# A change to a kernel

A Trainium2 kernel in raw Bass. Each change is traced through the code before it is run; then its result is given, and at the end why.

## The inputs

From the reference program:

~~~python
D_MODEL = 1024
BATCH = 1
SEQ = 512
DEPTH = 2
DEC_BATCH = 1
DEC_SEQ = 32
PAST_LEN = 1024
CHUNK = 64
N_EVEN = (DEPTH + 1) // 2
N_ODD = DEPTH // 2
D_A = D_MODEL // 2
D_B = D_MODEL // 2
CONV_A_WIDTH = 31
POOL_WINDOWS = (2, 4, 8, 16)
N_POOL_GROUPS = len(POOL_WINDOWS)
D_POOL_GROUP = D_B // N_POOL_GROUPS
POOL_BUF = max(POOL_WINDOWS) - 1
D_IN_EVEN = 2 * D_A + D_B
D_C = D_MODEL
CONV_C_WIDTH = 3
PEER_HEADS = 8
PEER_NKEYS = 128
PEER_EXPERTS = PEER_NKEYS * PEER_NKEYS
PEER_TOPK = 16
PEER_DQ = 256
PEER_DHALF = PEER_DQ // 2
PEER_BLOCK = 128
N_MOD = 6
EPS = 1e-6
kernel_name = 'hybrid_conv_pool_peer_stream_step'
~~~

The reference program's inputs, by name, type and shape:

~~~text
x_prompt: float32 [1, 512, 1024]
x_sample: float32 [1, 32, 1024]
state_conv_a: float32 [1, 1, 30, 512]
state_pool_b: float32 [1, 1, 15, 512]
state_conv_c: float32 [1, 1, 2, 1024]
c_prompt: float32 [1, 1024]
c_sample: float32 [1, 1024]
norm_mix_g: float32 [2, 1024]
norm_ffn_g: float32 [2, 1024]
w_ada: float32 [2, 1024, 6144]
b_ada: float32 [2, 6144]
w_in_even: float32 [1, 1024, 1536]
dw_a: float32 [1, 31, 512]
db_a: float32 [1, 512]
ln_a_g: float32 [1, 512]
ln_a_b: float32 [1, 512]
w_pool: float32 [1, 4, 128, 128]
pool_scale: float32 [1, 512]
w_out_even: float32 [1, 1024, 1024]
w_in_odd: float32 [1, 1024, 3072]
dw_c: float32 [1, 3, 1024]
w_out_odd: float32 [1, 1024, 1024]
peer_wq: float32 [2, 1024, 2048]
peer_k1: float32 [2, 8, 128, 128]
peer_k2: float32 [2, 8, 128, 128]
peer_u: float32 [2, 16384, 1024]
peer_v: float32 [2, 16384, 1024]
final_g: float32 [1024]
~~~

## The kernel

This version passes the check below. Parts that the changes do not touch are left out, as marked.

~~~python
from contextlib import ExitStack, contextmanager
import numpy as np
import concourse.bass as bass
from concourse import mybir
ALU = mybir.AluOpType
ACT = mybir.ActivationFunctionType
AX = mybir.AxisListType
F32 = mybir.dt.float32
F16 = mybir.dt.float16
U32 = mybir.dt.uint32
P = 128
D = 1024
KD = D // P
LAYERS = 2
NP_, NS_ = 512, 32
T = NP_ + NS_
# ... lines 17 to 19 left out
KA = DA // P
# ... lines 21 to 23 left out
HEADS, NKEYS, TOPK = 8, 128, 16
# ... lines 25 to 29 left out
PAIRS = 4
U_SCALE, W_SCALE = 32.0, 16.0
GROUPS = NKEYS // 4
BODIES = GROUPS // 2
AHEAD = GROUPS
SUB = 8
# ... lines 36 to 47 stand in the diff
EARLY = 4
FIRST_SLOTS = (0, 2, 1, 3)
# ... lines 50 to 57 left out
ODD_ORDER = (2, 3, 4, 5, 0, 1)
EA_PAD, EB_PAD, EC_PAD = WA - 1, PB, WC - 1
EA_W, EB_W, EC_W = T + 2 * EA_PAD, T + 2 * EB_PAD, T + 2 * EC_PAD
# ... lines 61 to 71 left out
    def at(self, ahead=0):
# ... lines 73 to 92 left out
class Walk:
# ... lines 94 to 97 left out
        (self.act if reader == "act" else self.dve).n += n
        return self.use.n - 1
# ... lines 100 to 111 stand in the diff
    for tile in ROUTE:
        for i in range(SPAN[tile]):
            for j in range(4):
                block[m, j] = n
# ... lines 116 to 133 left out
TURN_NO = {_t: ROUTE.index(_t) + 1 for _t in ROUTE}
# ... lines 135 to 147 left out
def place(u):
    return PAIR_OF[u]
# ... lines 150 to 166 left out
FIRST_USES = POOL_AT + KA + 1
def _schedule():
    use = act = 0
    pairs = [u % (PAIRS - 1) for u in range(FIRST_USES)]
# ... lines 171 to 197 left out
def build(nc, xT, vectors, state_a, state_b, state_c, w_pool, keys, whole_w, split_w, U, V,
          out_y, out_ap, out_as, out_bp, out_bs, out_cp, out_cs, gates_dram, act_dram, x_dram):
    with ExitStack() as ctx:
        def sb(name, shape, dt=F32):
            return ctx.enter_context(nc.sbuf_tensor(name, shape, dt))
        def sem(name):
            return ctx.enter_context(nc.semaphore(name))
        X = sb("X", [P, KD, T])
        H = sb("H", [P, KD, T])
        ACCF = sb("ACC", [P, KD * T])
        ACC = ACCF[:, :].rearrange("p (k t) -> p k t", k=KD)
# ... lines 209 to 214 left out
        ident = sb("ident", [P, P])
        iota = sb("iota", [P, TOPK])
        pairs = sb("pairs", [P, P, 2], F16)
        mod = sb("mod", [P, LAYERS, 6 * KD, 2])
        scale = sb("scale", [P, LAYERS, 2, KD, 2])
        stat = sb("stat", [P, 3, T])
# ... lines 221 to 227 stand in the diff
            v = arena[:, at:at + n]
            if dt is not F32:
                v = v.bitcast(dt)
            names = "abcd"[:len(shape)]
            if len(shape) > 1:
                sizes = {k: s for k, s in zip(names, shape)}
                v = v.rearrange(f"p ({' '.join(names)}) -> p {' '.join(names)}", **sizes)
            return v
# ... lines 236 to 244 left out
        EA = part(0, KA, EA_W)
        EB = part(2416, KA, EB_W)
        CONV = part(4712, KA, EB_W)
# ... lines 248 to 250 left out
        PT = part(12448, 2, KA, EB_W)
        ada_at = [part(7008, SLOT), part(12448, SLOT), ring[:, 1, :], ring[:, 3, :],
                  H[:, :, :].rearrange("p k t -> p (k t)")[:, 0:SLOT], ring[:, 1, :], ring[:, 0, :]]
        taps = [home[:, i * P:(i + 1) * P] for home, n in (
            (part(17040, 8 * P), 8), (early[:, 1464:1464 + 4 * P], 4), (part(11104, 2 * P), 2), (taps_home, 2)) for i in range(n)]
        BG = part(0, KD, T)
# ... lines 257 to 268 stand in the diff
        ZT = part(8704 + QBUF * T, 4, NKEYS)
        QS = part(8704 + QBUF * T + 4 * NKEYS, NQ, NS_)
        V16 = arena[:, 14848:15872].rearrange("p (t h j k) -> p t h j k", t=4, h=HEADS, j=2)
        V5 = part(15872, 2, 2, TOPK)
# ... lines 273 to 289 left out
        GG = small[:, 400:528].rearrange("p (h k) -> p h k", h=HEADS)
        P8 = small[:, 528:656].bitcast(U32).rearrange("p (h k) -> p h k", h=HEADS)
        KEYS = small[:, 656:912].rearrange("p (j n) -> p j n", j=2)
        stage = ACCF[:, 0:4096].rearrange("p (s g t e) -> p s g t e", s=2, g=BODIES, t=BATCH)
        HM = [a.bitcast(F16).rearrange("p (s k t) -> p s k t", s=2, k=KD) for a in (ACCF[:, :], part(8768, KD * T))]
        X16 = X[:, :, :].rearrange("p k t -> p (k t)").bitcast(F16).rearrange("p (k n) -> p k n", k=KD)
        def h16(k, h, s):
# ... lines 297 to 305 stand in the diff
        vec_in, x_in, state_in, pool_in, keys_in = (sem(x) for x in "vec_in x_in state_in pool_in keys_in".split())
        mm_done = sem("mm_done")
        act_read = sem("act_read")
        dve_read = sem("dve_read")
        consts_made, pads_made, c_in = sem("consts_made"), sem("pads_made"), sem("c_in")
        ada_in = [sem(f"ada_in{i}") for i in range(7)]
        early_high, early_split = sem("early_high"), sem("early_split")
        rows_done, rows_read, turn_done, turn_read = (sem(x) for x in "rows_done rows_read turn_done turn_read".split())
        pooled, z_made, z_high = sem("pooled"), sem("z_made"), sem("z_high")
        c_sigmoid, cact_ready, mod_ready = sem("c_sigmoid"), sem("cact_ready"), sem("mod_ready")
        sq_ready, std_ready, xn_ready, h_ready = (sem(x) for x in "sq_ready std_ready xn_ready h_ready".split())
        glu_ready, conv_ready, centered, ln_sig, z_ready = (
            sem(x) for x in "glu_ready conv_ready centered ln_sig z_ready".split())
        shifted, exped, gates_ready = sem("shifted"), sem("exped"), sem("gates_ready")
        hot_ready, keys_found = sem("hot_ready"), sem("keys_found")
        g_written = [sem(f"g_written{i}") for i in range(2)]
        raw_in = [sem(f"raw_in{i}") for i in range(2)]
        high_made = [sem(f"high_made{i}") for i in range(2)]
        split = [sem(f"split{i}") for i in range(2)]
        act_stored = [sem(f"act_stored{i}") for i in range(2)]
        act_in = [sem(f"act_in{i}") for i in range(2)]
        x_stored, x_back = sem("x_stored"), sem("x_back")
        hm_high, hm_split = sem("hm_high"), sem("hm_split")
        h_high, h_split, wf_ready, w_high = sem("h_high"), sem("h_split"), sem("wf_ready"), sem("w_high")
# ... lines 330 to 336 stand in the diff
        g_in, w_ready = sem("g_in"), sem("w_ready")
        dve_step, pool_step, y_ready, y_out, state_out = (sem(x) for x in "dve_step pool_step y_ready y_out state_out".split())
        SEG = ((0, NP_, 0), (NP_, T, 1))
        mod_at = {"sh1": 0, "sc1": 1, "g1": 2, "sh2": 3, "sc2": 4, "g2": 5}
        CONSTS = 5
        MID = NP_ // 2
        COLS = (slice(0, MID), slice(MID, T))
        HALF_SEG = (((0, MID, 0),), ((MID, NP_, 0), (NP_, T, 1)))
        PASSES = ((0, 0), (0, 1), (1, 0))
        def ps(u, n=T):
            return PS[:, place(u), 0:n]
        def ps_row(u):
            return PS[:, place(u), AT_PS:AT_PS + T]
# ... lines 350 to 356 stand in the diff
            def load_ada(s):
                i, before = ada_buffer(s)
                if before is not None:
                    sp.wait_ge(rows_done, before + 1)
                sp.dma_start(ada_at[i], whole_w[s]).then_inc(ada_in[i], 16)
            def load_raw(lane, src, n):
                if n is not None:
                    sp.wait_ge(split[lane], n)
                sp.dma_start(raw[lane], src).then_inc(raw_in[lane], 16)
            def group_of(source, l, group):
                return source[l, group] if isinstance(group, int) else \
                    source[l, bass.ds(group, 1)].rearrange("o p n -> (o p) n")
# ... lines 369 to 375 stand in the diff
                        if n == 2:
                            load_raw(0, split_w[0], None)
                        load_ada(s)
                    sp.wait_ge(rows_done, FIRST_SLOTS.index(1) + 1)
# ... lines 380 to 383 left out
                    sp.wait_ge(hm_split, KD)
                    load_ada(EARLY + 2)
                    sp.wait_ge(split[1], 1)
# ... lines 387 to 401 left out
                else:
                    for i in range(IN_SLOTS[1] + 4):
                        if i < IN_SLOTS[1]:
                            src = split_w[7 + ODD_ORDER[i]]
                        elif i < IN_SLOTS[1] + 2:
                            src = whole_w[2 * ADA_SLOTS + 2 + i - IN_SLOTS[1]]
                        else:
                            src = split_w[7 + i - 2]
                        load_raw(i % 2, src, BEFORE[0][i % 2] + GROUPS + i // 2)
                    q_slot = 7 + IN_SLOTS[1] + 2
                sp.dma_start(keyT[:, :, :], keys[l]).then_inc(keys_in, 16)
                for h in range(2):
                    sp.wait_ge(dve_read, RESIDUAL[l][h])
                    sp.dma_start(x_dram.rearrange("p (k t) -> p k t", k=KD)[:, :, COLS[h]], X[:, :, COLS[h]]).then_inc(x_stored, 16)
                for lane in range(2):
# ... lines 417 to 422 stand in the diff
                    load_raw(lane, ahead_of, BEFORE[l][lane] + m // 2 + 1)
                def store_act(m):
                    sp.wait_ge(act_read, U_ACT[l] + BLOCK_AT[m, 3] + 1)
                    sp.dma_start(act_dram[:, m, :], ahead[:, m % 2, :, :].rearrange("p j t -> p (j t)")).then_inc(
                        act_stored[m % 2], 16)
# ... lines 428 to 434 stand in the diff
                    for i in range(SPAN[tile]):
                        u_turn(m)
# ... lines 437 to 442 left out
                for m in range(GROUPS - 2, GROUPS):
                    u_turn(m)
                    if m == GROUPS - 2:
                        for s in range(2):
                            sp.wait_ge(g_written[s], 16 * (l + 1) * NBATCH // 2)
# ... lines 448 to 457 stand in the diff
                sp.wait_ge(mm_done, U_USE[l] + U_USES)
                sp.dma_start(X[:, :, :].rearrange("p k t -> p (k t)"), x_dram).then_inc(x_back, 16)
                def next_g(body):
# ... lines 461 to 479 stand in the diff
                v_turn(BODIES - 2)
            for h in range(2):
                for i in range(4):
                    sp.wait_ge(y_ready, KD * h + 2 * i + 2)
                    sp.dma_start(out_y[:, 2 * i:2 * i + 2, COLS[h]], H[:, 2 * i:2 * i + 2, COLS[h]]).then_inc(y_out, 16)
            sp.wait_ge(y_out, 16 * 8)
            sp.wait_ge(state_out, 16 * 6)
        @block.tensor
        def _(pe):
# ... lines 489 to 503 left out
            def project(u, i, h, ks, start, stop, ready=None):
                for k in ks:
                    if ready is not None:
                        ready(k)
                    for c in range(2):
                        at = k * 512 + (2 * i + c) % 4 * P
                        for n, (pw, ph) in enumerate(PASSES):
                            mm = pe.matmul(ps_pair(u, h)[:, c, :], parts[i // 2][:, pw, at:at + P], Z16[:, ph, k, COLS[h]],
# ... lines 512 to 602 left out
            def queries(l):
# ... lines 604 to 607 left out
                for c in range(4, NQ):
# ... lines 609 to 612 left out
                    for k in range(KD):
                        for n, (pw, ph) in enumerate(PASSES):
                            for half in range(2):
                                mm = pe.matmul(ps_row(u)[:, COLS[half]], parts[lane][:, pw, k * 512 + c % 4 * P:k * 512 + (c % 4 + 1) * P],
# ... lines 617 to 622 left out
            def scores(l, c):
                u = begin("act")
                pe.wait_ge(act_read, Q_ACT[l] + QUERY_AT[c] + 1)
                for t in range(4):
                    mm = pe.matmul(PS[:, place(u), t * P:(t + 1) * P], QT[:, c % QBUF, t * P:(t + 1) * P], keyT[:, c, :],
                                   start=True, stop=True)
                mm.then_inc(mm_done, 1)
            def sample_scores(l):
                u = begin("act")
                pe.wait_ge(act_read, Q_ACT[l] + QUERY_AT[NQ - 1] + 1)
                for x in range(4):
                    for g in range(4):
                        c, at = 4 * g + x, g * NS_
# ... lines 636 to 647 stand in the diff
                for k in range(KD):
                    for n, (pu, ph) in enumerate(PASSES):
                        for half in range(2):
# ... lines 651 to 663 stand in the diff
                    b, e = 4 * half + i // 2, i % 2
                    for n in range(2):
                        mm = pe.matmul(ps(u, 1024)[:, i * P:(i + 1) * P], E2[:, buf, b, :, e], G1[:, buf, n, b, :, e],
                                       start=(n == 0), stop=(n == 1))
                mm.then_inc(mm_done, 1)
            def expert_chunk(lane, grp, c, halves, first=False, last=False):
                i = c // 2
                for j in range(4):
                    if c == 0 and 0 in halves:
                        pe.wait_ge(w_ready, wts.at(j + 1))
# ... lines 674 to 680 stand in the diff
            def v_group(lane, first=False):
                pe.wait_ge(split[lane], lanes[lane].at(1))
                for c in range(KD):
                    mm = expert_chunk(lane, lane, c, range(2), first)
                mm.then_inc(v_done, 1)
                wts.n += 4
                lanes[lane].n += 1
            def last_v_group(l):
                split_ready(1)
                def pair(i, h):
                    u = w.take("dve")
                    for c in range(2):
                        mm = expert_chunk(1, 1, 2 * i + c, (h,), last=True)
                    mm.then_inc(mm_done, 1)
                    last[place(u)] = ("dve", w.dve.at())
                for i in range(4):
# ... lines 697 to 703 stand in the diff
                    half_sums(2 * l + 1, 1, begin("dve"))
                wts.n += 4
            for l in range(LAYERS):
                if l == 0:
# ... lines 708 to 712 left out
                    column_sums(begin("dve"), H, range(KD), KD, sq_ready, 1).then_inc(mm_done, 1)
# ... lines 714 to 759 left out
                    for n, k in enumerate((0, 1, 3, 2)):
# ... lines 761 to 764 left out
                        for a, b, s in SEG:
                            mm = pe.matmul(ps(u_sum)[:, a:b], ones[:, :], CONV[:, k, a + s * EA_PAD:b + s * EA_PAD],
# ... lines 767 to 781 left out
                else:
# ... lines 783 to 788 left out
                    for i in range(4):
                        if i % 2 == 0:
                            split_ready(i // 2)
                        project(begin("dve"), i, 0, range(KD), True, True,
                                lambda k: pe.wait_ge(z_ready, KA + k + 1)).then_inc(mm_done, 1)
# ... lines 794 to 796 left out
                for tile in ROUTE:
                    for i in range(SPAN[tile]):
                        lane = m % 2
                        pe.wait_ge(split[lane], lanes[lane].at(1))
# ... lines 801 to 807 stand in the diff
                                gate_step((FIRST_BATCH[tile] + s // 2) % 2, s % 2)
                        lanes[lane].n += 1
                        m += 1
                for m in range(GROUPS - 2, GROUPS):
                    lane = m % 2
                    pe.wait_ge(split[lane], lanes[lane].at(1))
# ... lines 814 to 823 left out
        def _(act):
            w, lanes, cast = Walk(), (Count(), Count()), Count()
            def next_use():
                act.wait_ge(mm_done, w.use.at(1))
                return w.take("act")
# ... lines 829 to 899 left out
            for l in range(LAYERS):
# ... lines 901 to 1052 left out
                act.copy(S5, PS[:, place(u), 0:512].rearrange("p (x n) -> p x n", x=4)).then_inc(act_read, 1)
                def gelu(dst):
                    u = next_use()
                    act.activation(dst, ps_row(u), ACT.Gelu_apprx_tanh,
                                   scale=1.0 / U_SCALE).then_inc(act_read, 1)
                def room(m):
# ... lines 1059 to 1065 stand in the diff
                    act.activation(GT, ps(u)[:, 2 * P:3 * P], ACT.Copy, scale=W_SCALE).then_inc(act_read, 1)
                def take_gates(n, half):
# ... lines 1068 to 1071 left out
                    act.copy(stage[:, n % 2, :, SUB * half:SUB * (half + 1), :],
                             ps(u, 1024).rearrange("p (t g e) -> p g t e", t=SUB, e=8)).then_inc(act_read, 1)
                m = 0
                for tile in ROUTE:
                    for i in range(SPAN[tile]):
                        room(m)
# ... lines 1078 to 1084 stand in the diff
                            for s in gate_steps(tile, i, j):
                                take_gates(FIRST_BATCH[tile] + s // 2, s % 2)
# ... lines 1087 to 1129 left out
        def _(pool):
            steps = 0
            def link(ins):
                nonlocal steps
                steps += 1
                ins.then_inc(pool_step, 1)
                pool.wait_ge(pool_step, steps)
# ... lines 1137 to 1151 left out
            for l in range(LAYERS):
                if l:
                    pool.wait_ge(w_ready, NKEYS + 2)
                    pool.memset(EC[:, :, 0:EC_PAD], 0.0).then_inc(pads_made, 1)
                    pool.dma_start(EC[:, :, EC_PAD + NP_:2 * EC_PAD + NP_], state_c).then_inc(c_in, 16)
# ... lines 1157 to 1176 stand in the diff
            carried = [0]
            def next_use():
                dve.wait_ge(mm_done, w.use.at(1))
                return w.take("dve")
            def link(ins):
                ins.then_inc(dve_step, 1)
                step.n += 1
                settle(dve_step, step.at())
# ... lines 1185 to 1196 left out
            def half_inverse_root(norm, h, meanwhile=None):
                t, u = COLS[h], next_use()
                dve.tensor_scalar(stat[:, 0, t], ps_pair(u, h)[:, 0, :], 1.0 / D, EPS, ALU.mult, ALU.add).then_inc(dve_read, 1)
                if meanwhile is not None:
                    meanwhile()
                dve.wait_ge(half_root, 2 * norm + h + 1)
                link(dve.tensor_tensor(stat[:, 1, t], stat[:, 0, t], stat[:, 2, t], ALU.mult))
                link(dve.tensor_tensor(stat[:, 1, t], stat[:, 1, t], stat[:, 2, t], ALU.mult))
                link(dve.tensor_scalar(stat[:, 1, t], stat[:, 1, t], -0.5, 1.5, ALU.mult, ALU.add))
                link(dve.tensor_tensor(stat[:, 2, t], stat[:, 1, t], stat[:, 2, t], ALU.mult))
            def half_norm(norm, h, dst, meanwhile=None):
                half_inverse_root(norm, h, meanwhile)
                t, made = COLS[h], (2 * norm + h) * KD
                for k in range(KD):
                    dve.tensor_tensor(H[:, k, t], X[:, k, t], stat[:, 2, t], ALU.mult).then_inc(half_xn, 1)
                if norm % 2 == 0:
                    dve.wait_ge(x_stored, 16 * (norm + h + 1))
                for k in range(KD):
                    dve.wait_ge(half_mod, made + k + 1)
                    dve.tensor_copy(dst(0, k), H[:, k, t]).then_inc(h_high, 1)
                    dve.wait_ge(h_high, made + k + 1)
                    dve.tensor_tensor(dst(1, k), H[:, k, t], dst(0, k), ALU.subtract).then_inc(h_split, 1)
# ... lines 1219 to 1263 left out
            for l in range(LAYERS):
# ... lines 1265 to 1501 left out
                    if c % 4 == 3:
                        low(c // 4 % 2, U_SCALE)
# ... lines 1504 to 1512 stand in the diff
                def candidates(best, n):
                    link(dve.tensor_tensor(CAND[:, 0:n, :].rearrange("p h (a b) -> p h a b", a=TOPK),
                                           best[:, :, 0, :].unsqueeze(3).to_broadcast(shape(n)),
                                           best[:, :, 1, :].unsqueeze(2).to_broadcast(shape(n)), ALU.add))
# ... lines 1517 to 1544 left out
                def normalize(tile, n):
                    dve.wait_ge(exped, l * len(ROUTE) + TURN_NO[tile])
                    link(dve.tensor_reduce(ZS[:, 0:n], GG[:, 0:n, :], AX.X, ALU.add))
                    link(dve.reciprocal(RZ[:, 0:n], ZS[:, 0:n]))
# ... lines 1549 to 1557 stand in the diff
                    link(dve.tensor_copy(ROW_I, by_1))
                    link(dve.tensor_scalar(ROW_I, ROW_I, 2, None, ALU.logical_shift_right))
                    link(dve.tensor_copy(PART_A, ROW_I))
                    link(dve.scalar_tensor_tensor(out=PART_A, in0=PART_A, scalar=508.0, in1=by_1, op0=ALU.mult, op1=ALU.add))
                    link(dve.scalar_tensor_tensor(out=PART_A, in0=by_2, scalar=4.0, in1=PART_A, op0=ALU.mult, op1=ALU.add))
# ... lines 1563 to 1584 stand in the diff
                    one.then_inc(dve_step, 1)
                    step.n += 1
# ... lines 1587 to 1591 left out
                for tile in ROUTE:
# ... lines 1593 to 1595 left out
                    for i in range(SPAN[tile]):
# ... lines 1597 to 1600 left out
                            link(pick(0, n))
                        if i == (0 if tile == SAMPLE else 2):
# ... lines 1603 to 1623 stand in the diff
                        m += 1
# ... lines 1625 to 1631 stand in the diff
                def weights_low(group):
                    grp = group % 2
                    for j in range(4):
                        wf.n += 1
                        dve.wait_ge(w_high, wf.at())
                        dve.tensor_tensor(WT[:, grp, 1, j, :], AB[:, grp, j, :], WT[:, grp, 0, j, :], ALU.subtract).then_inc(
                            w_ready, 1)
                def final(ks, h):
                    for k in ks:
                        dve.scalar_tensor_tensor(out=H[:, k, COLS[h]], in0=X[:, k, COLS[h]], scalar=vecs("final_g")[:, k:k + 1],
# ... lines 1642 to 1682 stand in the diff
                    expert_pair(i, 0)
                if not last:
                    low(0, U_SCALE)
                for i in range(2, 4):
                    expert_pair(i, 0)
# ... lines 1688 to 1696 stand in the diff
                    final(range(2), 0)
                expert_pair(3, 1)
                if last:
                    final(range(2, KD), 0)
                dve.wait_ge(dve_read, w.dve.at())
            half_inverse_root(3, 1)
            final(range(KD), 1)
def kernel(**inputs):
# ... lines 1705 to 1731 left out
    split = [slots(w) for w in (x["w_in_even"][0], x["peer_wq"][0], x["w_in_odd"][0], x["peer_wq"][1])]
# ... lines 1733 to 1762 left out
~~~

## The check

Each version is built for the chip and then run in the instruction-level simulator with its race detector on. The run must end, and the outputs must be finite and agree with the reference within bounds. A version can fail by a data race, a semaphore race, a deadlock, NaN or inf, wrong values, a read of memory that it has not written, or a refusal by the build. The simulator fills memory that was never written with NaN and refuses most reads of bytes that still belong to an earlier tile.

## Change 1, to the kernel above

~~~diff
--- before.py
+++ after.py
@@ -36,12 +36,17 @@
 BATCH = 2 * SUB
 QBUF = 4
 SAMPLE = 4
-ROUTE = (SAMPLE, 0, 1, 2, 3)
-SPAN = {SAMPLE: 2, 0: 7, 1: 7, 2: 7, 3: 7}
-PICKS = NS_ * HEADS * TOPK // P
-V_HOMES = 4
-SUMS_FROM, SUMS_BY = 8, 2
-TILE_BATCHES = {t: 0 if t == SAMPLE else P // BATCH for t in ROUTE}
+OWN_TILE = 3
+ROUTE = (SAMPLE, OWN_TILE, 0, 1, 2)
+SPAN = {SAMPLE: 4, OWN_TILE: 5, 0: 7, 1: 7, 2: 7}
+OWN = 96
+OWN_AT = OWN_TILE * P
+OWN_SEG = slice(OWN_AT, OWN_AT + OWN)
+DENSE = T - OWN
+PICKS = HEADS * TOPK
+BLOCK = 4
+V_HOMES = 8
+TILE_BATCHES = {t: (NS_ if t == SAMPLE else P - OWN if t == OWN_TILE else P) // BATCH for t in ROUTE}
 NBATCH = sum(TILE_BATCHES.values())
 ADA_SLOTS, IN_SLOTS, OUT_SLOTS, Q_SLOTS = 12, (3, 6), 2, 4
 BEFORE = ((5, 4), (5 + GROUPS + 6, 4 + GROUPS + 6))
@@ -100,12 +105,18 @@
     def steps(self, act=0, dve=0):
         return (self.use, act + dve), (self.act, act), (self.dve, dve)
 def turn_group(tile):
-    return None if tile == SAMPLE else SPAN[tile] - 3
+    if TILE_BATCHES[tile] == 0:
+        return None
+    return SPAN[tile] - (3 if TILE_BATCHES[tile] == P // BATCH else 2)
 def gate_steps(tile, i, j):
-    if tile == SAMPLE:
-        return range(0)
+    if TILE_BATCHES[tile] < P // BATCH:
+        return range(j, j + 1) if TILE_BATCHES[tile] and i == SPAN[tile] - 1 else range(0)
     first = i - (SPAN[tile] - 2)
     return range(8 * first + 2 * j, 8 * first + 2 * j + 2) if first >= 0 else range(0)
+def dense_at(tile, b):
+    if tile == SAMPLE:
+        return NP_ - OWN + b * BATCH
+    return tile * P + b * BATCH
 def _u_phase():
     n = m = 0
     block, gate, turned = {}, {}, {}
@@ -221,7 +232,7 @@
         carrier = sb("carrier", [P, 4])
         arena = sb("arena", [P, 18176])
         taps_home = sb("taps", [P, 2 * P])
-        spare_home = sb("fold", [P, NS_])
+        spare_home = sb("which", [P, 1])
         def part(at, *shape, dt=F32):
             n = int(np.prod(shape))
             assert at + n <= 18176, at + n
@@ -257,12 +268,11 @@
         EC = part(4352, KD, EC_W)
         YO = part(13120, KD, EC_W)
         YS = early[:, 0:D]
-        v_home = [ACCF[:, i * D:(i + 1) * D] for i in range(V_HOMES)]
-        own = taps_home[:, :].rearrange("p (a n) -> p a n", a=8)
-        OWN_ACT, OWN_GATE, OWN_W, PART_A, PART_B = (own[:, i, :] for i in range(5))
-        ACT_I, ROW_I = own[:, 5, :].bitcast(U32), own[:, 6, :].bitcast(U32)
-        WHICH = own[:, 7, 0:1]
-        FOLD = spare_home[:, :]
+        v_home = [home[:, i * D:(i + 1) * D] for home in (ACCF, H[:, :, :].rearrange("p k t -> p (k t)"))
+                  for i in range(V_HOMES // 2)]
+        OWN_GATE, OWN_ACT, OWN_W = part(17408, PICKS), part(17536, PICKS), part(17664, PICKS)
+        ACT_I, ROW_I = part(17792, PICKS, dt=U32), part(17920, PICKS, dt=U32)
+        WHICH = spare_home[:, 0:1]
         S = part(0, 4, NQ, NKEYS)
         S5 = part(8192, 4, NKEYS)
         QT = part(8704, QBUF, T)
@@ -297,9 +307,10 @@
             at = NP_ * h + WIDTHS[h] * s
             return X16[:, k, at:at + WIDTHS[h]]
         ahead = H[:, :, :].rearrange("p (a j) t -> p a j t", a=2)
-        AB = part(0, 2, 4, NP_)
-        GB = arena[:, 4096:4096 + 2 * NP_ * 8]
-        WT = part(12288, 2 * 4 * NP_).bitcast(F16).rearrange("p (g s j t) -> p g s j t", g=2, s=2, j=4)
+        AB = part(0, 2, 4, DENSE)
+        GB = arena[:, 4096:4096 + 2 * DENSE * 8]
+        WT = part(12288, 2 * 4 * DENSE).bitcast(F16).rearrange("p (g s j t) -> p g s j t", g=2, s=2, j=4)
+        PART_A = part(6656, PICKS)
         raw = [ring[:, i, :] for i in range(2)]
         parts = [ring[:, 2 + i, :].bitcast(F16).rearrange("p (s n) -> p s n", s=2) for i in range(2)]
         PS = ctx.enter_context(nc.psum_tensor("PS", [P, PAIRS, 1024], F32))
@@ -330,7 +341,7 @@
         half_sq, half_root, half_xn, half_mod = (sem(x) for x in "half_sq half_root half_xn half_mod".split())
         squares_added = sem("squares_added")
         v_done = sem("v_done")
-        rows_found, own_in, sums_done, fold_made = (sem(x) for x in "rows_found own_in sums_done fold_made".split())
+        rows_found, own_in, sums_done = (sem(x) for x in "rows_found own_in sums_done".split())
         v_in = [sem(f"v_in{i}") for i in range(V_HOMES)]
         spare = sb("spare", [P, 1])
         taps_made = sem("taps_made")
@@ -350,7 +361,8 @@
         def ps_pair(u, h):
             return PS[:, place(u), :].rearrange("p (b c) -> p b c", b=2)[:, :, 0:WIDTHS[h]]
         def ps_expert(i, h):
-            return PS[:, 2 * h + i // 2, 512 * (i % 2):512 * (i % 2) + 512].rearrange("p (b c) -> p b c", b=2)
+            n = (MID, DENSE - MID)[h]
+            return PS[:, 2 * h + i // 2, 512 * (i % 2):512 * (i % 2) + 2 * n].rearrange("p (b c) -> p b c", b=2)
         block = ctx.enter_context(nc.Block())
         @block.sync
         def _(sp):
@@ -369,7 +381,7 @@
             sp.dma_start(vec[:, :], vectors).then_inc(vec_in, 16)
             sp.dma_start(X[:, :, :], xT).then_inc(x_in, 16)
             view = gates_dram.rearrange("p g t e -> g p (t e)")
-            of_prompt = act_dram.rearrange("p m (j t) -> p m j t", j=4)
+            of_token = act_dram.rearrange("p m (j t) -> p m j t", j=4)
             for l in range(LAYERS):
                 if l == 0:
                     for n, s in enumerate(FIRST_SLOTS):
@@ -417,6 +429,11 @@
                     load_raw(lane, split_w[q_slot + lane], BEFORE[l][lane] - 1)
                 for lane in range(2):
                     load_raw(lane, U[l, lane], BEFORE[l][lane])
+                def load_act(lane, src):
+                    for at, to in ((0, OWN_AT), (OWN_SEG.stop, T)):
+                        n = to - at
+                        dst = 0 if at == 0 else OWN_AT
+                        sp.dma_start(AB[:, lane, :, dst:dst + n], src[:, :, at:to]).then_inc(act_in[lane], 16)
                 def u_turn(m):
                     lane = m % 2
                     ahead_of = U[l, m + 2] if m + 2 < GROUPS else V[l, m + 2 - GROUPS]
@@ -428,7 +445,7 @@
                 def spill(tile, b):
                     n = FIRST_BATCH[tile] + b
                     sp.wait_ge(act_read, U_ACT[l] + GATE_AT[tile, 2 * b + 1] + 1)
-                    sp.dma_start(gates_dram[:, :, tile * P + b * BATCH:tile * P + (b + 1) * BATCH, :],
+                    sp.dma_start(gates_dram[:, :, dense_at(tile, b):dense_at(tile, b) + BATCH, :],
                                  stage[:, n % 2, :, :, :]).then_inc(g_written[n % 2], 16)
                 m = 0
                 for tile in ROUTE:
@@ -448,10 +465,10 @@
                         for k in range(2):
                             if k:
                                 sp.wait_ge(g_in, 16 * (l * BODIES + k))
-                            sp.dma_start(GB[:, k * NP_ * 8:(k + 1) * NP_ * 8], view[k][:, 0:NP_ * 8]).then_inc(g_in, 16)
+                            sp.dma_start(GB[:, k * DENSE * 8:(k + 1) * DENSE * 8], view[k][:, 0:DENSE * 8]).then_inc(g_in, 16)
                         for k in range(2):
                             sp.wait_ge(act_stored[k], 16 * (l * BODIES + 1))
-                            sp.dma_start(AB[:, k, :, :], of_prompt[:, k, :, 0:NP_]).then_inc(act_in[k], 16)
+                            load_act(k, of_token[:, k, :, :])
                     store_act(m)
                 for lane in range(2):
                     sp.wait_ge(act_stored[lane], 16 * (l + 1) * BODIES)
@@ -461,19 +478,18 @@
                     sp.wait_ge(w_ready, body * 8 + (l * NKEYS + 10))
                     sp.wait_ge(g_in, body * 16 + 16 * (l * BODIES + 2))
                     if isinstance(body, int):
-                        dst, src = GB[:, (body % 2) * NP_ * 8:(body % 2 + 1) * NP_ * 8], view[body + 2][:, 0:NP_ * 8]
+                        dst, src = GB[:, (body % 2) * DENSE * 8:(body % 2 + 1) * DENSE * 8], view[body + 2][:, 0:DENSE * 8]
                     else:
-                        dst = GB[:, bass.ds((body % 2) * (NP_ * 8), NP_ * 8)]
-                        src = view[bass.ds(body + 2, 1)].rearrange("o p n -> (o p) n")[:, 0:NP_ * 8]
+                        dst = GB[:, bass.ds((body % 2) * (DENSE * 8), DENSE * 8)]
+                        src = view[bass.ds(body + 2, 1)].rearrange("o p n -> (o p) n")[:, 0:DENSE * 8]
                     sp.dma_start(dst, src).then_inc(g_in, 16)
                 def v_turn(body):
                     for lane in range(2):
                         group = body * 2 + (2 + lane)
                         load_raw(lane, group_of(V, l, group), body + (BEFORE[l][lane] + BODIES + 1))
                         sp.wait_ge(w_ready, body * 8 + (l * NKEYS + 4 * lane + 4 + 2))
-                        src = of_prompt[:, group, :, 0:NP_] if isinstance(group, int) else \
-                            of_prompt[:, bass.ds(group, 1), :, :].rearrange("p o j t -> p (o j) t")[:, :, 0:NP_]
-                        sp.dma_start(AB[:, lane, :, :], src).then_inc(act_in[lane], 16)
+                        load_act(lane, of_token[:, group, :, :] if isinstance(group, int) else
+                                 of_token[:, bass.ds(group, 1), :, :].rearrange("p o j t -> p (o j) t"))
                 with sp.Fori(0, BODIES - 2) as body:
                     v_turn(body)
                     next_g(body)
@@ -636,12 +652,12 @@
                         mm = pe.matmul(PS[at:at + NS_, place(u), x * NKEYS:(x + 1) * NKEYS], QS[:, c, :], keyT[:, c, :],
                                        start=True, stop=True)
                 mm.then_inc(mm_done, 1)
-            def fold_samples(l):
+            def own_to_columns(l):
                 u = begin("dve")
-                pe.wait_ge(fold_made, 1)
                 pe.wait_ge(sums_done, PICKS * (l + 1))
                 for k in range(KD):
-                    mm = pe.matmul(ps(u)[:, k * NS_:(k + 1) * NS_], YS[:, k * P:(k + 1) * P], FOLD, start=True, stop=True)
+                    mm = pe.matmul(ps(u, D)[:, k * P:k * P + OWN], YS[0:OWN, k * P:(k + 1) * P], ident[0:OWN, 0:OWN],
+                                   start=True, stop=True)
                 mm.then_inc(mm_done, 1)
             def u_block(lane, j):
                 u = begin("act")
@@ -651,13 +667,23 @@
                             mm = pe.matmul(ps_row(u)[:, COLS[half]], parts[lane][:, pu, k * 512 + j * P:k * 512 + (j + 1) * P],
                                            h16(k, half, ph), start=(k == n == 0), stop=(k == KD - 1 and n == 2))
                 mm.then_inc(mm_done, 1)
-            def turn_picks(n):
+            def turn_picks(n, sample):
                 u = begin("act")
                 pe.wait_ge(keys_found, n)
                 pe.wait_ge(gates_ready, n)
-                for j in range(2):
-                    pe.transpose(ps(u)[:, j * P:(j + 1) * P], KEYS[:, j, :], ident[:, :])
-                pe.transpose(ps(u)[:, 2 * P:3 * P], GG.rearrange("p h k -> p (h k)"), ident[:, :]).then_inc(mm_done, 1)
+                if sample:
+                    for g in range(4):
+                        at = g * NS_
+                        for j in range(2):
+                            pe.matmul(PS[at:at + NS_, place(u), j * P:j * P + NS_], KEYS[:, j, 0:NS_], ident[:, at:at + NS_],
+                                      start=True, stop=True)
+                        mm = pe.matmul(PS[at:at + NS_, place(u), 2 * P:2 * P + NS_], GG[:, 0:2, :].rearrange("p h k -> p (h k)"),
+                                       ident[:, at:at + NS_], start=True, stop=True)
+                else:
+                    for j in range(2):
+                        pe.transpose(ps(u)[:, j * P:(j + 1) * P], KEYS[:, j, :], ident[:, :])
+                    mm = pe.transpose(ps(u)[:, 2 * P:3 * P], GG.rearrange("p h k -> p (h k)"), ident[:, :])
+                mm.then_inc(mm_done, 1)
             def gate_step(buf, half):
                 u = begin("act")
                 for i in range(SUB):
@@ -674,7 +700,7 @@
                     for n, (pv, pw) in enumerate(PASSES):
                         for h in halves:
                             mm = pe.matmul(ps_expert(i, h)[:, c % 2, :], parts[lane][:, pv, j * D + c * P:j * D + (c + 1) * P],
-                                           WT[:, grp, pw, j, h * MID:(h + 1) * MID],
+                                           WT[:, grp, pw, j, (0, MID)[h]:(MID, DENSE)[h]],
                                            start=(first and c % 2 == 0 and j == n == 0), stop=(last and j == 3 and n == 2),
                                            skip_group_check=True)
                 return mm
@@ -697,7 +723,7 @@
                     pair(i, 0)
                 pair(0, 1)
                 half_sums(2 * l + 1, 0, begin("dve"))
-                fold_samples(l)
+                own_to_columns(l)
                 for i in range(1, 4):
                     pair(i, 1)
                 if l + 1 == LAYERS:
@@ -801,7 +827,7 @@
                         for j in range(4):
                             u_block(lane, j)
                             if j == 0 and i == turn_group(tile):
-                                turn_picks(l * len(ROUTE) + TURN_NO[tile])
+                                turn_picks(l * len(ROUTE) + TURN_NO[tile], tile == SAMPLE)
                             for s in gate_steps(tile, i, j):
                                 if s % 2 == 0:
                                     pe.wait_ge(hot_ready, l * NBATCH + FIRST_BATCH[tile] + s // 2 + 1)
@@ -1059,7 +1085,7 @@
                     stored = l * BODIES + m // 2
                     if stored:
                         act.wait_ge(act_stored[m % 2], 16 * stored)
-                def take_picks(n):
+                def take_picks():
                     u = next_use()
                     act.copy(IT, ps(u, 2 * P).rearrange("p (j t) -> p j t", j=2))
                     act.activation(GS[:, 0, :], ps(u)[:, 2 * P:3 * P], ACT.Copy, scale=W_SCALE)
@@ -1078,7 +1104,7 @@
                         for j in range(4):
                             gelu(ahead[:, m % 2, j, :])
                             if j == 0 and i == turn_group(tile):
-                                take_picks(tile)
+                                take_picks()
                             if (i, j) == ((1, 0) if tile == SAMPLE else (2, 1)):
                                 act.wait_ge(shifted, l * len(ROUTE) + TURN_NO[tile])
                                 act.activation(GG, GG, ACT.Exp).then_inc(exped, 1)
@@ -1157,20 +1183,28 @@
                 pool.wait_ge(rows_found, l + 1)
                 for s in range(2):
                     pool.wait_ge(g_written[s], 16 * (l + 1) * NBATCH // 2)
-                def gather_rows(i):
+                def gather_row(i):
+                    home = i % V_HOMES
                     if i >= V_HOMES:
                         pool.wait_ge(sums_done, PICKS * l + i - V_HOMES + 1)
-                    pool.indirect_dma_start(v_home[i % V_HOMES], None, V.rearrange("l g p (j n) -> (l g p j) n", j=4),
-                                            bass.IndirectOffsetOnAxis(ap=ROW_I[:, i:i + 1], axis=0)).then_inc(v_in[i % V_HOMES], 16)
-                for i in range(V_HOMES):
-                    gather_rows(i)
+                    pool.indirect_dma_start(v_home[home][0:OWN, :], None, V.rearrange("l g p (j n) -> (l g p j) n", j=4),
+                                            bass.IndirectOffsetOnAxis(ap=ROW_I[0:OWN, i:i + 1], axis=0)).then_inc(v_in[home], 16)
+                def gather_act(i):
+                    pool.indirect_dma_start(OWN_ACT[0:OWN, i:i + 1], None, act_dram.rearrange("p m (n o) -> (p m n) o", o=1),
+                                            bass.IndirectOffsetOnAxis(ap=ACT_I[0:OWN, i:i + 1], axis=0)).then_inc(own_in, 16)
+                for i in range(V_HOMES // 2):
+                    gather_row(i)
                 for lane in range(2):
                     pool.wait_ge(act_stored[lane], 16 * (l + 1) * BODIES)
-                for i in range(PICKS):
-                    pool.indirect_dma_start(OWN_ACT[:, i:i + 1], None, act_dram.rearrange("p m (n o) -> (p m n) o", o=1),
-                                            bass.IndirectOffsetOnAxis(ap=ACT_I[:, i:i + 1], axis=0)).then_inc(own_in, 16)
-                for i in range(V_HOMES, PICKS):
-                    gather_rows(i)
+                for i in range(2 * BLOCK):
+                    gather_act(i)
+                for i in range(V_HOMES // 2, V_HOMES):
+                    gather_row(i)
+                for n in range(2, PICKS // BLOCK):
+                    for i in range(BLOCK * n, BLOCK * (n + 1)):
+                        gather_act(i)
+                    for i in range(BLOCK * n, BLOCK * (n + 1)):
+                        gather_row(i)
         @block.vector
         def _(dve):
             w, step, lanes, wf = Walk(), Count(), (Count(), Count()), Count()
@@ -1504,9 +1538,9 @@
                 dve.wait_ge(act_read, q_done + 2 * NQ + 1)
                 link(find(lambda x: V5[:, x // 2, x % 2, :], lambda x: I5[:, x // 2, x % 2, :], lambda x: S5[:, x, :], 4))
                 if l == 0:
-                    link(dve.tensor_reduce(FOLD, ident[:, :].rearrange("p (g t) -> p t g", g=4), AX.X, ALU.add))
-                    link(dve.tensor_tensor(PART_A, FOLD, pairs[:, 0:NS_, 0], ALU.mult))
-                    dve.tensor_reduce(WHICH, PART_A, AX.X, ALU.add).then_inc(fold_made, 1)
+                    link(dve.tensor_tensor(taps_home[:, 0:P], ident[:, :], pairs[:, :, 0], ALU.mult))
+                    link(dve.tensor_reduce(WHICH, taps_home[:, 0:P], AX.X, ALU.add))
+                    link(dve.tensor_scalar(WHICH, WHICH, float(OWN_AT), None, ALU.add))
                 u_base = w.use.n
                 def shape(n):
                     return [P, n, TOPK, TOPK]
@@ -1549,9 +1583,8 @@
                     dve.tensor_tensor(GG[:, 0:n, :], GG[:, 0:n, :], RZ[:, 0:n].unsqueeze(2).to_broadcast([P, n, TOPK]),
                                       ALU.mult).then_inc(gates_ready, 1)
                 def rows_of_picks():
-                    by_1, by_2 = KEYS[:, 0, 0:PICKS], KEYS[:, 1, 0:PICKS]
+                    by_1, by_2 = KEYS[:, 0, :], KEYS[:, 1, :]
                     link(dve.tensor_scalar(PART_A, by_1, float(T), WHICH, ALU.mult, ALU.add))
-                    link(dve.tensor_scalar(PART_A, PART_A, float(NP_), None, ALU.add))
                     link(dve.scalar_tensor_tensor(out=PART_A, in0=by_2, scalar=float(AHEAD * 4 * T), in1=PART_A,
                                                   op0=ALU.mult, op1=ALU.add))
                     link(dve.tensor_copy(ACT_I, PART_A))
@@ -1563,22 +1596,31 @@
                     link(dve.tensor_scalar(PART_A, PART_A, float(l * NKEYS * NKEYS), None, ALU.add))
                     dve.tensor_copy(ROW_I, PART_A).then_inc(rows_found, 1)
                 def own_sum(i):
-                    home, by = v_home[i % V_HOMES], OWN_W[:, i:i + 1]
-                    dve.wait_ge(v_in[i % V_HOMES], 16 * (l * (PICKS // V_HOMES) + i // V_HOMES + 1))
+                    home = i % V_HOMES
+                    rows, by = v_home[home][0:OWN, :], OWN_W[0:OWN, i:i + 1]
+                    dve.wait_ge(v_in[home], 16 * (l * (PICKS // V_HOMES) + i // V_HOMES + 1))
                     if i:
                         dve.wait_ge(sums_done, PICKS * l + i)
-                        ins = dve.scalar_tensor_tensor(out=YS, in0=home, scalar=by, in1=YS, op0=ALU.mult, op1=ALU.add)
+                        ins = dve.scalar_tensor_tensor(out=YS[0:OWN, :], in0=rows, scalar=by, in1=YS[0:OWN, :],
+                                                       op0=ALU.mult, op1=ALU.add)
                     else:
-                        ins = dve.tensor_scalar(YS, home, by, None, ALU.mult)
+                        ins = dve.tensor_scalar(YS[0:OWN, :], rows, by, None, ALU.mult)
                     ins.then_inc(sums_done, 1)
+                def own_block(n):
+                    at = slice(BLOCK * n, BLOCK * (n + 1))
+                    dve.wait_ge(own_in, 16 * (PICKS * l + BLOCK * (n + 1)))
+                    link(dve.tensor_tensor(OWN_W[0:OWN, at], OWN_ACT[0:OWN, at], OWN_GATE[0:OWN, at], ALU.mult))
+                    for i in range(BLOCK * n, BLOCK * (n + 1)):
+                        own_sum(i)
                 def hot(tile, b):
                     n = FIRST_BATCH[tile] + b
                     if n >= 2:
                         before = [(t, n - 2 - FIRST_BATCH[t]) for t in ROUTE if 0 <= n - 2 - FIRST_BATCH[t] < TILE_BATCHES[t]][0]
                         dve.wait_ge(mm_done, u_base + GATE_AT[before[0], 2 * before[1] + 1] + 1)
                     buf = n % 2
+                    at = b * BATCH + (OWN if tile == OWN_TILE else 0)
                     def of(values):
-                        return values[:, b * BATCH:(b + 1) * BATCH].rearrange("p (b e) -> p b e", e=2).unsqueeze(2).to_broadcast(
+                        return values[:, at:at + BATCH].rearrange("p (b e) -> p b e", e=2).unsqueeze(2).to_broadcast(
                             [P, SUB, P, 2])
                     row = pairs[:, :, :].unsqueeze(1).to_broadcast([P, SUB, P, 2])
                     one = dve.tensor_tensor(G1[:, buf, 1, :, :, :], row, of(IT[:, 0, :]), ALU.is_equal)
@@ -1603,21 +1645,20 @@
                             pick(1, n).then_inc(keys_found, 1)
                         if i == (1 if tile == SAMPLE else 2):
                             normalize(tile, n)
-                        if tile == SAMPLE and i == 0:
-                            dve.wait_ge(keys_found, l * len(ROUTE) + 1)
+                        if tile == OWN_TILE and i == 2:
+                            dve.wait_ge(keys_found, l * len(ROUTE) + TURN_NO[tile])
                             rows_of_picks()
-                        if tile == SAMPLE and i == 1:
-                            dve.wait_ge(gates_ready, l * len(ROUTE) + 1)
-                            link(dve.tensor_scalar(OWN_GATE, GG[:, 0:2, :].rearrange("p h k -> p (h k)"), W_SCALE, None, ALU.mult))
+                            dve.wait_ge(gates_ready, l * len(ROUTE) + TURN_NO[tile])
+                            link(dve.tensor_scalar(OWN_GATE, GG[:, :, :].rearrange("p h k -> p (h k)"), W_SCALE, None, ALU.mult))
                         if i == turn_group(tile):
                             dve.wait_ge(act_read, q_done + 2 * NQ + 1 + TURN_AT[tile] + 1)
                             link(dve.tensor_tensor(GS[:, 1, :], GT, GS[:, 0, :], ALU.subtract))
                             hot(tile, 0)
                             hot(tile, 1)
-                        if tile != SAMPLE and i == turn_group(tile) + 1:
+                        if TILE_BATCHES[tile] == 8 and i == turn_group(tile) + 1:
                             for b in range(2, 6):
                                 hot(tile, b)
-                        if tile != SAMPLE and i == turn_group(tile) + 2:
+                        if TILE_BATCHES[tile] == 8 and i == turn_group(tile) + 2:
                             for b in range(6, 8):
                                 hot(tile, b)
                         low(m % 2, U_SCALE)
@@ -1625,7 +1666,7 @@
                 w.take("act", U_USES)
                 def weigh(group):
                     grp = group % 2
-                    gates = GB[:, (group // 2 % 2) * NP_ * 8:(group // 2 % 2 + 1) * NP_ * 8].rearrange("p (t e) -> p t e", e=8)
+                    gates = GB[:, (group // 2 % 2) * DENSE * 8:(group // 2 % 2 + 1) * DENSE * 8].rearrange("p (t e) -> p t e", e=8)
                     for j in range(4):
                         a = AB[:, grp, j, :]
                         dve.tensor_tensor(a, a, gates[:, :, 4 * grp + j], ALU.mult).then_inc(wf_ready, 1)
@@ -1642,41 +1683,44 @@
                                                  in1=stat[:, 2, COLS[h]], op0=ALU.mult, op1=ALU.mult).then_inc(y_ready, 1)
                 def expert_pair(i, h):
                     next_use()
+                    pieces = ((0, MID, 0),) if h == 0 else ((MID, OWN_AT, 0),) + (
+                        ((OWN_SEG.stop, NP_, 0),) if OWN_SEG.stop < NP_ else ()) + ((NP_, T, 1),)
                     for c in range(2):
-                        k, t = 2 * i + c, slice(h * MID, (h + 1) * MID)
-                        ins = dve.scalar_tensor_tensor(out=X[:, k, t], in0=ps_expert(i, h)[:, c, :],
+                        k = 2 * i + c
+                        for a, b, s in pieces:
+                            at = a - h * MID - (OWN if a >= OWN_SEG.stop else 0)
+                            ins = dve.scalar_tensor_tensor(out=X[:, k, a:b], in0=ps_expert(i, h)[:, c, at:at + b - a],
+                                                           scalar=mod[:, l, mod_at["g2"] * KD + k, s:s + 1],
+                                                           in1=X[:, k, a:b], op0=ALU.mult, op1=ALU.add)
+                    ins.then_inc(dve_read, 1)
+                def own_back():
+                    v = ps(next_use(), D).rearrange("p (k t) -> p k t", k=KD)
+                    for k in range(KD):
+                        ins = dve.scalar_tensor_tensor(out=X[:, k, OWN_SEG], in0=v[:, k, 0:OWN],
                                                        scalar=mod[:, l, mod_at["g2"] * KD + k, 0:1],
-                                                       in1=X[:, k, t], op0=ALU.mult, op1=ALU.add)
+                                                       in1=X[:, k, OWN_SEG], op0=ALU.mult, op1=ALU.add)
                     ins.then_inc(dve_read, 1)
-                def samples_back():
-                    v = ps(next_use(), KD * NS_).rearrange("p (k t) -> p k t", k=KD)
-                    at = mod_at["g2"] * KD
-                    own_y = YS[:, 0:KD * NS_].rearrange("p (k t) -> p k t", k=KD)
-                    link(dve.tensor_tensor(own_y, v, mod[:, l, at:at + KD, 1:2].to_broadcast([P, KD, NS_]), ALU.mult))
-                    dve.tensor_tensor(X[:, :, NP_:T], X[:, :, NP_:T], own_y, ALU.add).then_inc(dve_read, 1)
                 def final(ks, h):
                     for k in ks:
                         dve.scalar_tensor_tensor(out=H[:, k, COLS[h]], in0=X[:, k, COLS[h]], scalar=vecs("final_g")[:, k:k + 1],
                                                  in1=stat[:, 2, COLS[h]], op0=ALU.mult, op1=ALU.mult).then_inc(y_ready, 1)
-                dve.wait_ge(act_in[0], 16 * (l * BODIES + 1))
+                dve.wait_ge(act_in[0], 32 * (l * BODIES + 1))
                 dve.wait_ge(g_in, 16 * (l * BODIES + 1))
                 weigh(0)
                 low(0, 1.0)
                 weights_low(0)
+                block = 0
                 for g in range(1, GROUPS):
-                    dve.wait_ge(act_in[g % 2], 16 * (l * BODIES + g // 2 + 1))
+                    dve.wait_ge(act_in[g % 2], 32 * (l * BODIES + g // 2 + 1))
                     dve.wait_ge(g_in, 16 * (l * BODIES + g // 2 + 1))
                     if g > 1:
                         dve.wait_ge(v_done, (GROUPS - 1) * l + g - 1)
                     weigh(g)
                     low(g % 2, 1.0)
                     weights_low(g)
-                    if g == SUMS_FROM:
-                        dve.wait_ge(own_in, 16 * PICKS * (l + 1))
-                        link(dve.tensor_tensor(OWN_W, OWN_ACT, OWN_GATE, ALU.mult))
-                    if SUMS_FROM <= g < SUMS_FROM + PICKS // SUMS_BY:
-                        for d in range(SUMS_BY):
-                            own_sum(SUMS_BY * (g - SUMS_FROM) + d)
+                    while block < (g - 1) * PICKS // (BLOCK * (GROUPS - 2)):
+                        own_block(block)
+                        block += 1
                 last = l + 1 == LAYERS
                 dve.wait_ge(x_back, 16 * (l + 1))
                 for i in range(2):
@@ -1688,9 +1732,9 @@
                 expert_pair(0, 1)
                 dve.wait_ge(dve_read, w.dve.at() - 1)
                 if last:
-                    half_inverse_root(3, 0, samples_back)
+                    half_inverse_root(3, 0, own_back)
                 else:
-                    half_norm(1, 0, lambda s, k: HM[1][:, s, k, COLS[0]], samples_back)
+                    half_norm(1, 0, lambda s, k: HM[1][:, s, k, COLS[0]], own_back)
                 for i in range(1, 3):
                     expert_pair(i, 1)
                 if last:
~~~

### Trace

1. The hunks in order.
- Constants: ROUTE (4,3,0,1,2), SPAN 4,5,7,7,7, OWN 96, DENSE 448, PICKS 128, BLOCK 4, V_HOMES 8.
- `turn_group`, `gate_steps` and `dense_at` handle partial tiles.
- `spare_home` becomes [P,1] for WHICH.
- `v_home` spreads over ACCF and H. OWN_* and the index tables move to arena 17408..18048. PART_A sits at 6656. AB, GB and WT shrink to 448 columns.
- `fold_made` goes. `ps_expert` packs 256 or 192 columns.
- `load_act` issues two DMAs on `act_in`. `spill`, `next_g` and `v_turn` follow.
- PE: `own_to_columns`, and a sample form of `turn_picks`.
- ACT: `take_picks()` loses its argument.
- Pool: act gathers in blocks on `own_in`, row gathers on `v_in`.
- DVE: WHICH, `rows_of_picks`, `own_sum`, `own_block`, `hot`, `expert_pair`, `own_back`, and waits of 32 on `act_in`.

2. Routing. The spans sum to 4+5+21 = 30 = GROUPS-2. Batches are 2 for SAMPLE, 2 for tile 3 and 8 for each of the other three, so NBATCH is 28, or 14 per stage slot. Turn groups are 2, 3 and 4. For a partial tile the last group gives s = 0..3 over j = 0..3, which is two batches. The DVE makes them at the turn group, one group earlier. The lines that build GATE_AT and place the spills are left out.

3. Dense columns. Tile 3 spills tokens 480..511 at 3*128 + 16b = 384..415. SAMPLE spills at 416..447. `load_act` copies tokens 0..383 to 0..383 and 480..543 to 384..447. The two orders agree. `hot` reads picks from column 96+16b for tile 3, which are tokens 480 on.

4. Arena. AB ends at 3584, GB at 4096+7168 = 11264, and WT spans 12288..15872. WT group 1 starts at 14080, above the 13120 end of HM[1], so `half_norm` can overlap only the finished group 0. The OWN arrays end at 18048, under 18176. PART_A at 6656 is inside S and GB. It is used at tile 3, i = 2, and GB loads wait for every `g_written`, so GB is later. Where CAND and its neighbours lie is left out.

5. Do the H homes clash with `ahead`? Rows 4..7 are issued after `pool.wait_ge(act_stored[lane], 16 * (l + 1) * BODIES)`, so every stored activation has left H. ACCF homes follow the `g_written` waits. Refills wait `sums_done` for the old row. Nothing overlaps.

6. Sample turn. lhsT is KEYS[:, j, 0:32], rhs is ident[:, at:at+32], and the output lies on partitions at..at+31. Element [m, n] is KEYS[at+n, j, m]: pick g*32+m for token n, as `sample_scores` lays out the head groups. The output starts 0, 32, 64 and 96 are legal column tiles. `take_picks` also copies columns 32..127 of each block, which hold older PSUM data. `hot` uses only columns 0..31, so those do not reach a gate.

7. Expert back-add. For h = 1 the pieces are (256,384) at 0, (480,512) at 480-256-96 = 128, and (512,544) at 160, ending at 192. `own_back` adds 384..479. `own_to_columns` has K = 96, M = 128, N = 96, with four blocks in each of two banks and none crossing a bank. `begin` waits for the last reader of the pair, which now supplies two banks. The placement table is left out; the h = 0 pairs are the ones drained. The columns are complete.

8. Indices. WHICH is p + 384, so ACT_I = by_2*32*4*544 + by_1*544 + token, below 128*69632 = 8912896, exact in fp32. Rows 96..127 are never gathered. WHICH is built through three `link` steps, so removing `fold_made` leaves no unordered reader.

9. `act_in`. Each turn adds 32 by two DMAs, and the DVE waits for 32*(l*16 + g//2 + 1), the full total. The next turn is issued after `w_ready` shows the group consumed. Each wait is met only by all DMAs issued so far.

10. `v_in[home]`. Row i+8 on a home is issued only after the sum of row i, which itself waited for that home. One transfer is in flight per semaphore. Layer 1 starts at 16*16, matching PICKS // V_HOMES.

11. Does `own_in` have the same property? Pool runs `for i in range(2 * BLOCK): gather_act(i)`: eight indirect DMAs, each adding 16 to the one semaphore, with no wait between them. The DVE in `own_block(0)` runs `dve.wait_ge(own_in, 16 * (PICKS * l + BLOCK * (n + 1)))`, which is 64 in layer 0. Up to 128 can arrive from the eight. The removed code waited for `16 * PICKS * (l + 1)`, the total of everything issued, so the order of arrival did not matter there. The threshold is now intermediate.

12. Can issue order rescue it? The Trainium skill's page "DMA: Bandwidth & Descriptors" says that the 16 engines finish independently, that two DMAs in flight on one semaphore can fill each other's count, and that nothing orders DMAs across engines. Gathers 4..7 can therefore contribute increments to the 64 while part of gather 0..3 is missing. `OWN_ACT[0:OWN, at]` is then read by `tensor_tensor` with columns possibly not landed.

13. Do later blocks close it? Before act gathers of block n, Pool issues rows up to 4n-1, whose wait is sums_done >= 4n-8. That proves blocks up to n-3 only. For n = 16 the threshold is 56 sums, so the DVE may still wait for block 14's acts, at 16*60, while 15's and 16's are in flight. The last block, 31, waits 16*128, the whole layer total, and is safe. Blocks 0..30 are exposed. The `v_in` wait follows the multiply and concerns other DMAs. The kernel elsewhere serialises such a stream: `if k: sp.wait_ge(g_in, ...)` stands between two loads on `g_in`.

14. Progress. At g = 2 the block count is 128//120 = 1 and at g = 31 it is 30*128//120 = 32, so all sums finish before `own_to_columns` waits for 128*(l+1). After `rows_found`, Pool waits for stores that do not wait for that layer's gathers, and for earlier sums, so no cycle appears.

15. Weighing. Layout, indices, PSUM columns and slot reuse close in the printed lines. The remaining fault is the wait at 64 on `own_in`, which increments of different gathers can meet. It is present on every schedule where Pool runs eight gathers ahead and is met first at block 0 of layer 0. The same hole could be reported as a data race on OWN_ACT, but the ambiguous count is the direct form. The forecast is a semaphore race.

Verdict before the run: it fails with a semaphore race (chance of passing: 22 in 100).

### Result

The version failed with a semaphore race.

~~~text
SemaphoreRace: DVE (I-27354) waits for semaphore $171 own_in >= 64, which can be met by Pool (I-23960) (incremented it to 16), Pool (I-23963) (incremented it to 32), Pool (I-23966) (incremented it to 48), Pool (I-23969) (incremented it to 64) and also by Pool (I-23996) (incremented it to 144), Pool (I-23999) (incremented it to 160), Pool (I-24002) (incremented it to 176), Pool (I-24005) (incremented it to 192): on hardware the wait may pass after either.
~~~

## Trying a fix

Steps 11 to 13 found it. DVE's `own_in >= 64` counts gathers 0..3 (16 to 64). The alternatives, 144 to 192, are gathers 8..11, block 2, issued before `gather_row(8)`, the first Pool wait on `sums_done` in the gather stream. Each block in flight needs its own count.

~~~diff
--- before.py
+++ after.py
@@ -342,5 +342,6 @@
         squares_added = sem("squares_added")
         v_done = sem("v_done")
-        rows_found, own_in, sums_done = (sem(x) for x in "rows_found own_in sums_done".split())
+        rows_found, sums_done = (sem(x) for x in "rows_found sums_done".split())
+        own_in = [sem(f"own_in{i}") for i in range(4)]
         v_in = [sem(f"v_in{i}") for i in range(V_HOMES)]
         spare = sb("spare", [P, 1])
@@ -1192,5 +1193,6 @@
                 def gather_act(i):
                     pool.indirect_dma_start(OWN_ACT[0:OWN, i:i + 1], None, act_dram.rearrange("p m (n o) -> (p m n) o", o=1),
-                                            bass.IndirectOffsetOnAxis(ap=ACT_I[0:OWN, i:i + 1], axis=0)).then_inc(own_in, 16)
+                                            bass.IndirectOffsetOnAxis(ap=ACT_I[0:OWN, i:i + 1], axis=0)).then_inc(
+                                                own_in[i // BLOCK % len(own_in)], 16)
                 for i in range(V_HOMES // 2):
                     gather_row(i)
@@ -1609,5 +1611,6 @@
                 def own_block(n):
                     at = slice(BLOCK * n, BLOCK * (n + 1))
-                    dve.wait_ge(own_in, 16 * (PICKS * l + BLOCK * (n + 1)))
+                    dve.wait_ge(own_in[n % len(own_in)],
+                                16 * BLOCK * (l * (PICKS // (BLOCK * len(own_in))) + n // len(own_in) + 1))
                     link(dve.tensor_tensor(OWN_W[0:OWN, at], OWN_ACT[0:OWN, at], OWN_GATE[0:OWN, at], ALU.mult))
                     for i in range(BLOCK * n, BLOCK * (n + 1)):
~~~

Acts of block n follow a row wait proving block n-3 summed, so block n-4 on the same semaphore was already waited for. Each wait then needs all 64 increments per block issued there. A layer gives each of four semaphores eight blocks, 512; layer 1 starts after `rows_found`. Three more semaphores are likely available. No Pool wait is added, so no new cycle appears. A hidden race in H or the left-out arena parts is the main risk. Chance of passing: 82 in 100.

The patched version passed the check.

The pass confirms that waits per semaphore remove the reported race, with values and bounds intact; the patched version was not run on a chip. It cures the fault: each wait asks for everything issued on its semaphore so far. No Pool wait is added and the gathers keep their lead, so the only cost is three semaphores. The fear of a hidden race in H or the left-out arena parts did not come true in this check.

## Why change 1 failed

For equal DMA increments such as these, a wait at an intermediate count is sound only when every increment it does not count is ordered after the wait or after the increments it counted. The Trainium skill's page "DMA: Bandwidth & Descriptors" gives the ground: engines finish independently. Before the change, one wait for `16 * PICKS * (l + 1)` took the layer's whole total. On a chip `OWN_ACT` columns could be multiplied before they land; that harm follows from the page and was not run.

The trace in hindsight. The forecast was right. Steps 11 and 12 decided it: an intermediate threshold on one semaphore, with later gathers free to fill it. Step 13 gave the correct limit, since row 4n-1 proves only blocks up to n-3; that limit is also what makes four semaphores enough.

Steps 11 and 15 speak only of the first eight gathers, which is true but not the whole lead. Rows 4 to 7 carry no `sums_done` wait, so twelve act gathers can be issued before the first one, and the message names the last four of these.

Steps 2, 4 and 7 left GATE_AT, CAND's place and the PSUM placement open as left-out lines. The patched version keeps that code, so its pass settles them for the check. The two-DMA `act_in` count closed in step 9 also stands there unchanged.

To carry over. When a wait for the whole total of a DMA stream is split into waits per block, check how many later DMAs on that semaphore can be issued before each wait passes. A semaphore reused by blocks needs the later block's increments ordered after the earlier block's wait, or after the increments that this wait counts; here the later gathers are issued only once the earlier wait has passed.
